# A change to a kernel

A Trainium2 kernel in Tile for eight cores. Each change is traced through the code before it is run; then its result is given, and at the end why.

## The inputs

From the reference program:

~~~python
D_MODEL = 1024
BATCH = 1
SEQ = 256
DEPTH = 2
GRID_W = 64
CTX_LEN = 256
BLOCK_Q = 128
RET_CHUNK = 128
ROPE_THETA = 10000.0
EPS = 1e-6
RET_HEADS = 8
RET_HEAD_DIM = 64
GQA_HEADS = 8
GQA_KV_HEADS = 2
GQA_HEAD_DIM = 64
GQA_GROUP = GQA_HEADS // GQA_KV_HEADS
MLA_HEADS = 8
MLA_Q_RANK = 384
MLA_KV_RANK = 256
MLA_NOPE = 64
MLA_ROPE = 32
MLA_V = 64
FFN_DIM = 2816
N_EXPERTS = 8
TOP_K = 2
EXPERT_DIM = 3584
RET_W = RET_HEADS * RET_HEAD_DIM
GQA_QW = GQA_HEADS * GQA_HEAD_DIM
GQA_KW = GQA_KV_HEADS * GQA_HEAD_DIM
L0_WIDTHS = (RET_W, RET_W, RET_W, RET_W, GQA_QW, GQA_KW, GQA_KW)
L0_IN = sum(L0_WIDTHS)
L0_SPLITS = tuple(int(v) for v in np.cumsum(L0_WIDTHS)[:-1])
L1_WIDTHS = (MLA_Q_RANK, MLA_KV_RANK, MLA_ROPE)
L1_IN = sum(L1_WIDTHS)
L1_SPLITS = tuple(int(v) for v in np.cumsum(L1_WIDTHS)[:-1])
kernel_name = "hybrid_retention_gqa_mla_moe_dit"
~~~

## The kernel

This version passes the check below. Parts that the changes do not touch are left out, as marked.

~~~python
import numpy as np
import concourse.bass as bass
from concourse import mybir
BF = mybir.dt.bfloat16
F32 = mybir.dt.float32
ACT = mybir.ActivationFunctionType
ALU = mybir.AluOpType
AX = mybir.AxisListType
GROUPS = [list(range(8))]
EPS = 1e-6
NE = 8
AXES = ("core_a", "core_b", "hbm")
# ... lines 13 to 29 left out
def rope_tables(rot_dim):
    n = 256
    row = np.repeat(np.arange(4), 64).astype(np.float32)
# ... lines 33 to 36 left out
    return (np.repeat(np.cos(ang), 2, axis=1).astype(np.float32),
            np.repeat(np.sin(ang), 2, axis=1).astype(np.float32))
def kernel(tc, ins, outs):
    nc = tc.nc
    V, S, G, T, SP = nc.vector, nc.scalar, nc.gpsimd, nc.tensor, nc.sync
    out = outs[0][0]
    cb_np, sb_np = rope_tables(64)
    cm_np, sm_np = rope_tables(32)
    cosb = nc.inline_tensor(cb_np, name="cosb")
    sinb = nc.inline_tensor(sb_np, name="sinb")
    csm = nc.inline_tensor(np.concatenate([cm_np, sm_np], axis=1), name="csm")
    ENG = [mybir.EngineType.PE, mybir.EngineType.Activation, mybir.EngineType.DVE]
    pid = SP.partition_id()
    with tc.sbuf_pool(name="sb", bufs=1) as P, \
# ... lines 51 to 62 stand in the diff
        CAP = 207 * 1024
        st = [0]
        placed = []
        ESTART = [3, 3, 3, 3, 5, 6, 7.1, 7.2]
        ESLOT = [0, 1, 2, 3, 4, 5, 0, 1]
        EBYTES = 7168 + 7168 + 8192
        for e in range(NE):
            placed.append((CAP - EBYTES * (ESLOT[e] + 1), EBYTES, ESTART[e], 7 + 0.1 * e))
        def sb(shape, dt, name, end=None):
            n = 2 if dt == BF else 4
            for x in shape[1:]:
                n *= x
            n = (n + 31) // 32 * 32
            a, b = st[0], END.get(name, 8) if end is None else end
            busy = sorted((o, m) for o, m, c, d in placed if c <= b and a <= d)
            if b <= 2:
                off = CAP - n
                for o, m in sorted(busy, key=lambda t: -(t[0] + t[1])):
                    if o < off + n and off < o + m:
                        off = o - n
                off = off // 32 * 32
            else:
                off = 0
                for o, m in busy:
                    if o < off + n and off < o + m:
                        off = o + m
            if not (0 <= off and off + n <= CAP): print("FAIL", name, n, a, b, [x for x in sorted(placed) if x[2] <= b and a <= x[3]])
            assert 0 <= off and off + n <= CAP, (name, off, n)
            placed.append((off, n, a, b))
            return P.tile(shape, dt, name=name, tag=name, offset=off)
        nt_ = [0]
        def tmp(shape, dt, name):
            nt_[0] += 1
            return sb(shape, dt, f"{name}_{nt_[0]}", end=st[0])
        bcount = [0]
        brange = [0, 8]
        def bank(dt=F32, at=None, n=1):
            if at is None:
                at = brange[0] + bcount[0] % (brange[1] - brange[0])
                bcount[0] += 1
            return PS.tile([128, n * (512 if dt == F32 else 1024)], dt, name=f"bank{at}", tag=f"bank{at}_{n}", offset=2048 * at)
        def dbg(name, ap):
            if DBG is not None:
                d = nc.dram_tensor("dbg_" + name, list(ap.shape), ap.dtype)
                nc.gpsimd.dma_start(out=d[:], in_=ap)
                DBG.append("dbg_" + name)
        def after(tile_elem, src_elem, eng=None):
            (eng or G).tensor_copy(tile_elem, src_elem)
        cc = sb([128, 2], BF, "cc")
        SP.dma_start(out=cc[:, 0:1], in_=ins["c"][0].unsqueeze(1))
        S.dma_start(out=cc[:, 1:2], in_=ins["c_ctx"][:].unsqueeze(1))
        ada0 = sb([128, 6144], BF, "ada0")
        SP.dma_start(out=ada0[:, 0:2048], in_=ins["l0_ada_w"][:, 0:2048])
        xtok = sb([64, 1024], BF, "xtok")
        SP.dma_start(out=xtok[0:32, :], in_=ins["x"][0])
        SP.dma_start(out=xtok[32:64, :], in_=ins["ctx"][0])
        lg = sb([128, 2], BF, "lg")
        for i in range(2):
            SP.dma_start(out=lg[:, i:i + 1],
                         in_=ins["l0_ret_log_decay"][i:i + 1, bass.ds(pid, 1)].broadcast_to([128, 1]))
        vst = sb([128, 128], BF, "vst")
        SP.dma_start(out=vst[0:48, :], in_=ins["l0_ada_b"].rearrange("(a p) -> a p", p=128))
        SP.dma_start(out=vst[48:96, :], in_=ins["l1_ada_b"].rearrange("(a p) -> a p", p=128))
        for i, k in enumerate(("l0_norm1_g", "l0_norm2_g", "l1_norm1_g", "l1_norm2_g")):
            SP.dma_start(out=vst[96 + 8 * i:104 + 8 * i, :], in_=ins[k].rearrange("(a p) -> a p", p=128))
        lgst = sb([5, 128], BF, "lgst")
        SP.dma_start(out=lgst[0:3, :], in_=ins["l1_q_lora_g"].rearrange("(a p) -> a p", p=128))
        SP.dma_start(out=lgst[3:5, :], in_=ins["l1_kv_lora_g"].rearrange("(a p) -> a p", p=128))
# ... lines 131 to 135 left out
        tmm = sb([128, 2, 64], F32, "tmm")
        tkr = sb([64, 64], F32, "tkr")
        rtr = sb([128, 8, 8], BF, "rtr")
        goff = {}
        def head_loads(dep):
            after(wqk[0:1, 0, 0:1], dep)
            win = ins["l0_w_in"].rearrange("(k p) n -> p k n", p=128)
# ... lines 143 to 150 left out
            SP.dma_start(out=ada0[:, 2048:6144], in_=ins["l0_ada_w"][:, 2048:6144])
            o = 0
            for k, n in (("l0_q_norm_g", 64), ("l0_k_norm_g", 64), ("l1_q_nope_g", 64), ("l1_k_nope_g", 64),
                         ("l1_q_rope_g", 32), ("l1_k_rope_g", 32)):
                SP.dma_start(out=grow[:, o:o + n], in_=ins[k][:].unsqueeze(0).broadcast_to([128, n]))
# ... lines 156 to 160 left out
        G.memset(idf[:], 1.0)
        G.affine_select(out=idf[:], in_=idf[:], pattern=[[-1, 128]], compare_op=ALU.is_equal, fill=0.0,
                        base=0, channel_multiplier=1)
        ident = sb([128, 128], BF, "ident")
        V.tensor_copy(ident[:], idf[:])
# ... lines 166 to 170 left out
        G.affine_select(out=triU[:], in_=one1[:], pattern=[[1, 128]], compare_op=ALU.is_gt, fill=0.0, base=0, channel_multiplier=-1)
        triE = sb([8, 3, 8], BF, "triE")
        G.affine_select(out=triE[:, 0:2, :], in_=one1[0:8, 0:16].rearrange("p (a e) -> p a e", a=2), pattern=[[0, 2], [1, 8]],
                        compare_op=ALU.is_gt, fill=0.0, base=0, channel_multiplier=-1)
        G.affine_select(out=triE[:, 2, :], in_=one1[0:8, 0:8], pattern=[[1, 8]],
                        compare_op=ALU.is_equal, fill=0.0, base=0, channel_multiplier=-1)
        iot = sb([128, 512], mybir.dt.float16, "iot")
        G.iota(iot[:], pattern=[[1, 512]], base=1, channel_multiplier=0, allow_small_or_imprecise_dtypes=True)
        onesd = sb([128, 128], BF, "onesd")
        V.memset(onesd[:], 1.0 / 1024)
        I32 = mybir.dt.int32
# ... lines 182 to 189 stand in the diff
                V.tensor_tensor(out=t[:], in0=y, in1=y, op=ALU.mult)
                V.scalar_tensor_tensor(t[:], t[:], -0.5, src, op0=ALU.mult, op1=ALU.mult)
                V.scalar_tensor_tensor(dst if i == 1 else y, t[:], 1.5, y, op0=ALU.add, op1=ALU.mult)
        ccf = sb([128, 2], F32, "ccf")
        V.tensor_copy(ccf[:], cc[:])
        cth = sb([128, 2], F32, "cth")
        S.activation(cth[:], ccf[:], ACT.Tanh, scale=0.5)
# ... lines 197 to 199 left out
        V.scalar_tensor_tensor(scf[:], cth[:], 1.0, ch[:], op0=ALU.add, op1=ALU.mult)
        sc = sb([128, 2, 2], BF, "sc")
        V.tensor_copy(sc[:, 0, :], scf[:])
        V.tensor_tensor(out=sc[:, 1, :], in0=scf[:], in1=sc[:, 0, :], op=ALU.subtract)
        pv = bank(BF)
        T.transpose(pv[:, 0:128], vst[:], ident[:])
        vt = sb([128, 128], F32, "vt")
        V.tensor_copy(vt[:], pv[:, 0:128])
        pl = bank(BF)
        T.transpose(pl[:, 0:5], lgst[:], ident[0:5, 0:5])
        lgn = sb([128, 5], F32, "lgn")
        V.tensor_copy(lgn[:], pl[:, 0:5])
        def ada_part(rhs, psum, w, j0, j1):
            for j in range(j0, j1):
                T.matmul(psum[:, 4 * (j - j0):4 * (j - j0) + 4], lhsT=w[:, j * 128:(j + 1) * 128],
                         rhs=rhs[:].rearrange("p z t -> p (z t)"), start=True, stop=True)
        def allgather(dst, src, pattern):
            with tc.collective(replica_groups=GROUPS, shared_outs=[dst], sems=1) as cc_:
                (recv,) = cc_.sems
                n = cc_.remote_dma_broadcast_einops(dst, src, remote_sem=recv, repeat=pattern)
                cc_.wait_inc(recv, n, acquire=[dst])
        def alltoall(dst, src, pattern):
            with tc.collective(replica_groups=GROUPS, shared_outs=[dst], sems=1) as cc_:
                (recv,) = cc_.sems
                n = cc_.remote_dma_broadcast_einops(dst, src, remote_sem=recv, rearrange=pattern)
                cc_.wait_inc(recv, n, acquire=[dst])
        def warm_pe(n, rhs, at):
            pb = bank(at=at)
            for _ in range(n):
                T.matmul(pb[:], lhsT=rhs[:, 0:128], rhs=rhs, start=True, stop=True)
        mod = [sb([128, 48, 2], F32, "mod0"), sb([128, 48, 2], F32, "mod1")]
        W = {}
        def weight_loads(dep):
            wo0 = sb([128, 8, 1024], BF, "wo0")
            after(wo0[0:1, 0, 0:1], dep)
            wo_v = ins["l0_w_out"]
            SP.dma_start(out=wo0[0:64, :, :], in_=wo_v[0:512, :].rearrange("(r p) n -> p r n", p=64))
            SP.dma_start(out=wo0[64:128, :, :], in_=wo_v[512:1024, :].rearrange("(r p) n -> p r n", p=64))
            fw13 = sb([128, 2, 8, 352], BF, "fw13")
            fw1, fw3 = fw13[:, 0], fw13[:, 1]
            SP.dma_start(out=fw1, in_=ins["l0_ffn_w1"].rearrange("(k p) n -> p k n", p=128))
            SP.dma_start(out=fw3, in_=ins["l0_ffn_w3"].rearrange("(k p) n -> p k n", p=128))
            fw2 = sb([128, 3, 1024], BF, "fw2")
            SP.dma_start(out=fw2[:, 0:2, :], in_=ins["l0_ffn_w2"][0:256, :].rearrange("(k p) n -> p k n", p=128))
            SP.dma_start(out=fw2[0:96, 2, :], in_=ins["l0_ffn_w2"][256:352, :])
            wi1 = sb([128, 8, 672], BF, "wi1")
            SP.dma_start(out=wi1[:], in_=ins["l1_w_in"].rearrange("(k p) n -> p k n", p=128))
            wuq = sb([128, 3, 96], BF, "wuq")
            SP.dma_start(out=wuq[:], in_=ins["l1_w_uq"].rearrange("(k p) n -> p k n", p=128)[:, :, bass.ds(pid * 96, 96)])
            wukv = sb([128, 2, 128], BF, "wukv")
            SP.dma_start(out=wukv[:], in_=ins["l1_w_ukv"].rearrange("(k p) n -> p k n", p=128)[:, :, bass.ds(pid * 128, 128)])
            SP.dma_start(out=tmm[:], in_=csm[:].rearrange("(t p) n -> p t n", p=128))
            SP.dma_start(out=tkr[0:32, :], in_=csm[bass.ds(pid * 32, 32), :])
            SP.dma_start(out=rtr[:], in_=ins["l1_router"].rearrange("(k p) e -> p k e", p=128))
            W.update(wo0=wo0, fw1=fw1, fw3=fw3, fw2=fw2, wi1=wi1, wuq=wuq, wukv=wukv)
        def ada_exchange(parts, tag, rhs):
# ... lines 256 to 258 left out
            for (l, w, j0, j1) in parts:
                pb = bank()
                n = 2 * (j1 - j0)
                ada_part(rhs, pb, w, j0, j1)
                V.tensor_reduce(pa[:, off:off + n].rearrange("p (j t) -> p j t", t=2),
                                pb[:, 0:2 * n].rearrange("p (j z t) -> p j t z", z=2, t=2), axis=AX.X, op=ALU.add)
# ... lines 265 to 269 left out
            allgather(pg[:], pa[:], "R p f -> S p R f")
            sm = sb([128, ncol], F32, "sm" + tag)
            V.tensor_reduce(sm[:], pg[:].rearrange("p r f -> p f r"), axis=AX.X, op=ALU.add)
            off = 0
            for (l, w, j0, j1) in parts:
                n = j1 - j0
                V.tensor_tensor(out=mod[l][:, j0:j1, :], in0=sm[:, off:off + 2 * n].rearrange("p (j t) -> p j t", t=2),
                                in1=vt[:, 48 * l + j0:48 * l + j1].unsqueeze(2).broadcast_to([128, n, 2]), op=ALU.add)
# ... lines 278 to 280 left out
        def mk_gain(l, i):
            j = 8 + 24 * i
            V.scalar_tensor_tensor(gsc[l][i][:], mod[l][:, j:j + 8, :], 1.0,
                                   vt[:, 96 + 16 * l + 8 * i:104 + 16 * l + 8 * i].unsqueeze(2).broadcast_to([128, 8, 2]),
                                   op0=ALU.add, op1=ALU.mult)
        mk_gain(0, 0)
        px = bank(BF)
        for k in range(8):
            T.transpose(px[:, k * 64:(k + 1) * 64], xtok[:, k * 128:(k + 1) * 128], ident[0:64, 0:64])
        xT = sb([128, 8, 64], F32, "xT")
        V.tensor_copy(xT[:], px[:, 0:512].rearrange("p (k t) -> p k t", t=64))
# ... lines 292 to 303 stand in the diff
            rsqrt(r[:], ms[:])
            xg = tmp([128, 8, nt], F32, "xg" + tg)
            s0 = mod[l][:, 24 * i:24 * i + 8, :]
            g0 = gsc[l][i][:]
            if nt == 64:
                v4 = lambda a: a.rearrange("p k (a t) -> p k a t", a=2)
                bc = lambda a: a.unsqueeze(3).broadcast_to([128, 8, 2, 32])
            else:
                v4 = lambda a: a
                bc = lambda a: a[:, :, 0:1].broadcast_to([128, 8, 32])
            rb = r[:].unsqueeze(1).broadcast_to([128, 8, nt])
            if gain_first:
                G.tensor_tensor(out=v4(xg[:]), in0=v4(src), in1=bc(g0), op=ALU.mult)
                V.tensor_tensor(out=xg[:], in0=xg[:], in1=rb, op=ALU.mult)
            else:
# ... lines 319 to 324 stand in the diff
        dbg("h1", hf[:])
        split(h1[:, 0], h1[:, 1], hf[:])
# ... lines 327 to 340 stand in the diff
        after(sc2[0:1, 0, 0:1], h1[0:1, 1, 7, 63:64])
        G.tensor_copy(sc2[:], sc[:])
        ada_exchange([(0, ada0, 16, 48)], "b", sc2)
        weight_loads(W["pgb"][0:1, 0, 0:1])
        wo0, fw1, fw3, fw2, wi1, wuq, wukv = (W[k] for k in ("wo0", "fw1", "fw3", "fw2", "wi1", "wuq", "wukv"))
        mk_gain(0, 1)
        lgf = sb([128, 2], F32, "lgf")
        V.tensor_copy(lgf[:], lg[:])
        dist = sb([128, 2, 256], F32, "dist")
        G.iota(dist[:], pattern=[[-128, 2], [1, 256]], base=0, channel_multiplier=-1,
# ... lines 351 to 365 left out
        V.tensor_tensor(out=dA[:], in0=dA[:], in1=t2[:], op=ALU.add)
# ... lines 367 to 369 left out
        V.tensor_tensor(out=dB[:], in0=t1[:], in1=t2[:], op=ALU.add)
# ... lines 371 to 376 left out
        for z in range(2):
            gz = growf[:, 64 * z:64 * z + 64].unsqueeze(1).broadcast_to([128, 2, 64])
# ... lines 379 to 381 left out
        def tok_lhs(hall, z, k, i):
            return hall[:, z, k].rearrange("p a r t -> p (a r t)")[:, 128 * i:128 * i + 128]
        ZK = [(z, k) for z in range(2) for k in range(8)]
# ... lines 385 to 392 left out
        rp = sb([128, 4, 2, 64], F32, "rp", end=1)
        aqT = sb([64, 512], F32, "aqT")
        akT = sb([64, 512], F32, "akT")
        pq = bank(at=7)
        ev1 = lambda a, e: a.rearrange("p z (d e) -> p z d e", e=2)[:, :, :, e]
        def scale_rows(i0, i1):
            c = slice(2 * i0, 2 * i1)
            V.tensor_scalar(qs[:, c], qs[:, c], EPS, None, op0=ALU.add)
            rsqrt(qr[:, c], qs[:, c])
            V.tensor_tensor(out=aqk[:, i0:i1], in0=rp[:, i0:i1],
                            in1=qr[:, c].rearrange("p (i z) -> p i z", z=2).unsqueeze(3).broadcast_to([128, i1 - i0, 2, 64]), op=ALU.mult)
            for i in range(i0, i1):
                T.transpose(pq[:, i * 128:(i + 1) * 128], aqk[:, i].rearrange("p z d -> p (z d)"), idf[:])
            t = slice(128 * i0, 128 * i1)
            V.tensor_copy(aqT[:, t], pq[0:64, t])
            S.copy(akT[:, t], pq[64:128, t])
        for i in range(4):
            pt = bank(at=i)
            for n, (z, k) in enumerate(ZK):
                T.matmul(pt[:, 0:320], lhsT=tok_lhs(hA, z, k, i), rhs=wtk[:, k, :], start=(n == 0), stop=(n == 15))
            V.tensor_copy(tok[:, i, :], pt[:, 0:320])
            jq = tmp([128, 64], F32, "jq")
            for z in range(2):
                S.activation(jq[:], pt[:, 128 + 64 * z:192 + 64 * z], ACT.Square, scale=0.125, accum_out=qs[:, 2 * i + z:2 * i + z + 1])
# ... lines 417 to 442 left out
        V.tensor_tensor(out=sdx[:].rearrange("p m n -> p (m n)"), in0=pA[:], in1=dA[:].rearrange("p m n -> p (m n)"), op=ALU.mult)
# ... lines 444 to 463 left out
        V.tensor_scalar(gv[:], mv[:, :, 1], EPS, None, op0=ALU.add)
# ... lines 465 to 470 left out
        V.tensor_tensor(out=cat[:, :, 0:64], in0=on[:], in1=sg[:], op=ALU.mult)
        def attend(qT, kT, vtile, nq, keys, oname, dt):
# ... lines 473 to 475 left out
            for i in range(nq):
                lo, hi = keys(i)
                pS = bank()
# ... lines 479 to 484 left out
            pO = bank()
            for i in range(nq):
                lo, hi = keys(i)
                n = hi - lo
                pT = bank(dt)
                for m in range(n):
                    T.transpose(pT[:, 128 * m:128 * m + 128], prob[:, i, 128 * m:128 * m + 128], ident[:] if dt == BF else idf[:])
                pTs = tmp([128, 512], dt, oname + "pt")
                if i % 2 == 0:
                    V.tensor_copy(pTs[:, 0:128 * n], pT[:, 0:128 * n])
                else:
                    S.copy(pTs[:, 0:128 * n], pT[:, 0:128 * n])
# ... lines 497 to 501 left out
        V.tensor_tensor(out=cat[:, :, 64:128], in0=pO[:, 0:256].rearrange("p (i d) -> p i d", d=64),
                        in1=rs[:].unsqueeze(2).broadcast_to([128, 4, 64]), op=ALU.mult)
        dbg("cat", cat[:])
        pc = bank()
        for i in range(4):
            T.transpose(pc[:, 128 * i:128 * i + 128], cat[:, i, :], idf[:])
        oS = sb([128, 2, 8, 2, 32], BF, "oS")
        for a in range(2):
            split(oS[:, 0, :, a, :], oS[:, 1, :, a, :], pc[:, 256 * a:256 * a + 256].rearrange("p (s t) -> p s t", t=32))
        oR = sb([128, 2, 8, 64], BF, "oR")
        alltoall(oR[:], oS[:].rearrange("p z s a t -> p z s (a t)"), "R p z S f -> S p z R f")
        sc3 = sb([128, 2, 2], BF, "sc3", end=1)
        after(sc3[0:1, 0, 0:1], oS[0:1, 1, 7, 1, 31:32])
        G.tensor_copy(sc3[:], sc[:])
# ... lines 516 to 519 left out
        def load_expert(dep):
            e = len(EW)
            o = CAP - EBYTES * (ESLOT[e] + 1)
            w1 = P.tile([128, 8, 448], BF, name=f"ew1_{e}", tag=f"ew1_{e}", offset=o)
            w3 = P.tile([128, 8, 448], BF, name=f"ew3_{e}", tag=f"ew3_{e}", offset=o + 7168)
            w2 = P.tile([128, 4, 1024], BF, name=f"ew2_{e}", tag=f"ew2_{e}", offset=o + 14336)
            EW.append((w1, w3, w2))
            if dep is not None:
                after(w1[0:1, 0, 0:1], dep)
            SP.dma_start(out=w1[:], in_=ins["l1_exp_w1"][e].rearrange("(k p) n -> p k n", p=128))
            SP.dma_start(out=w3[:], in_=ins["l1_exp_w3"][e].rearrange("(k p) n -> p k n", p=128))
            SP.dma_start(out=w2[:, 0:3, :], in_=ins["l1_exp_w2"][e][0:384, :].rearrange("(k p) n -> p k n", p=128))
            SP.dma_start(out=w2[:, 3, :], in_=ins["l1_exp_w2"][e][320:448, :])
        st[0] = 2
        def gate_bc(l, j, nt):
            g = mod[l][:, 8 * j:8 * j + 8, :]
            if nt == 64:
# ... lines 537 to 603 stand in the diff
        for n, (z, k) in enumerate(ZK):
            T.matmul(pl1[0:64, 0:384], lhsT=h3[:, z, k, :], rhs=wi1[:, k, 0:384], start=(n == 0), stop=(n == 15))
            T.matmul(pl2[0:64, 0:288], lhsT=h3[:, z, k, :], rhs=wi1[:, k, 384:672], start=(n == 0), stop=(n == 15))
        lss = sb([64, 3], F32, "lss")
        junk = sb([64, 384], BF, "junk")
        S.activation(junk[:, 0:384], pl1[0:64, 0:384], ACT.Square, scale=384.0 ** -0.5, accum_out=lss[:, 0:1])
        S.activation(junk[:, 0:256], pl2[0:64, 0:256], ACT.Square, scale=256.0 ** -0.5, accum_out=lss[:, 1:2])
        S.activation(junk[:, 0:32], pl2[0:64, 256:288], ACT.Square, scale=32.0 ** -0.5, accum_out=lss[:, 2:3])
        V.tensor_scalar(lss[:], lss[:], EPS, None, op0=ALU.add)
# ... lines 613 to 620 left out
        V.memset(tkr[32:64, 0:32], 1.0)
        V.memset(tkr[32:64, 32:64], 0.0)
        gkr = growf[0:64, goff["l1_k_rope_g"]:goff["l1_k_rope_g"] + 32]
        V.tensor_tensor(out=kC[:], in0=tkr[:, 0:32], in1=gkr, op=ALU.mult)
        V.tensor_tensor(out=kS[:], in0=tkr[:, 32:64], in1=gkr, op=ALU.mult)
        krn = sb([64, 2, 32], F32, "krn")
        V.scalar_tensor_tensor(krn[:, 0, :], pl2[0:64, 256:288], lr[:, 2:3], kC[:], op0=ALU.mult, op1=ALU.mult)
        V.scalar_tensor_tensor(krn[:, 1, :], pl2[0:64, 256:288], lr[:, 2:3], kS[:], op0=ALU.mult, op1=ALU.mult)
        ev = lambda a, e: a.rearrange("p (d e) -> p d e", e=2)[:, :, e]
        V.tensor_tensor(out=ev(lat[:, 704:736], 0), in0=ev(krn[:, 0, :], 0), in1=ev(krn[:, 1, :], 1), op=ALU.subtract)
        V.tensor_tensor(out=ev(lat[:, 704:736], 1), in0=ev(krn[:, 0, :], 1), in1=ev(krn[:, 1, :], 0), op=ALU.add)
        pt6 = bank()
# ... lines 633 to 665 stand in the diff
        V.tensor_copy(qro[:], pq1[:, 0:192].rearrange("p (i d) -> p i d", d=96)[:, :, 64:96])
        S.copy(nq[:, 2:6, :], pkv[:].rearrange("p (i d) -> p i d", d=128)[:, :, 0:64])
        mv1 = sb([128, 4, 64], BF, "mv1")
        S.copy(mv1[:], pkv[:].rearrange("p (i d) -> p i d", d=128)[:, :, 64:128])
        nsq = sb([128, 6, 64], F32, "nsq")
        V.tensor_tensor(out=nsq[:], in0=nq[:], in1=nq[:], op=ALU.mult)
        rsq = sb([128, 2, 32], F32, "rsq")
        V.tensor_tensor(out=rsq[:], in0=qro[:], in1=qro[:], op=ALU.mult)
        nss = sb([128, 8], F32, "nss")
        V.tensor_reduce(nss[:, 0:6], nsq[:], axis=AX.X, op=ALU.add)
        V.tensor_reduce(nss[:, 6:8], rsq[:], axis=AX.X, op=ALU.add)
        V.tensor_scalar(nss[:, 0:6], nss[:, 0:6], 1.0 / 64, EPS, op0=ALU.mult, op1=ALU.add)
        V.tensor_scalar(nss[:, 6:8], nss[:, 6:8], 1.0 / 32, EPS, op0=ALU.mult, op1=ALU.add)
# ... lines 679 to 685 left out
        V.tensor_scalar(gN[:, 0:2, :], gq.unsqueeze(1).broadcast_to([128, 2, 64]), sc96, None, op0=ALU.mult)
        V.tensor_copy(gN[:, 2:6, :], gk.unsqueeze(1).broadcast_to([128, 4, 64]))
        qC = sb([128, 2, 32], F32, "qC")
        qS = sb([128, 2, 32], F32, "qS")
        grb = gr.unsqueeze(1).broadcast_to([128, 2, 32])
        V.scalar_tensor_tensor(qC[:], tmm[:, :, 0:32], sc96, grb, op0=ALU.mult, op1=ALU.mult)
        V.scalar_tensor_tensor(qS[:], tmm[:, :, 32:64], sc96, grb, op0=ALU.mult, op1=ALU.mult)
        V.tensor_tensor(out=nq[:], in0=nq[:], in1=nr[:, 0:6].unsqueeze(2).broadcast_to([128, 6, 64]), op=ALU.mult)
        qcat = sb([128, 2, 96], F32, "qcat")
        kn = sb([128, 4, 64], F32, "kn")
        V.tensor_tensor(out=qcat[:, :, 0:64], in0=nq[:, 0:2, :], in1=gN[:, 0:2, :], op=ALU.mult)
        V.tensor_tensor(out=kn[:], in0=nq[:, 2:6, :], in1=gN[:, 2:6, :], op=ALU.mult)
        V.tensor_tensor(out=qro[:], in0=qro[:], in1=nr[:, 6:8].unsqueeze(2).broadcast_to([128, 2, 32]), op=ALU.mult)
        qrs = sb([128, 2, 32], F32, "qrs")
        V.tensor_tensor(out=qrs[:], in0=qro[:], in1=qS[:], op=ALU.mult)
        V.tensor_tensor(out=qro[:], in0=qro[:], in1=qC[:], op=ALU.mult)
        e2 = lambda a, e: a.rearrange("p i (d e) -> p i d e", e=2)[:, :, :, e]
        V.tensor_tensor(out=e2(qcat[:, :, 64:96], 0), in0=e2(qro[:], 0), in1=e2(qrs[:], 1), op=ALU.subtract)
        V.tensor_tensor(out=e2(qcat[:, :, 64:96], 1), in0=e2(qro[:], 1), in1=e2(qrs[:], 0), op=ALU.add)
        pqt = bank()
        for i in range(2):
            T.transpose(pqt[0:96, 128 * i:128 * i + 128], qcat[:, i, :], idf[:])
        pkt = bank()
        for i in range(4):
            T.transpose(pkt[0:64, 128 * i:128 * i + 128], kn[:, i, :], idf[:])
        mqT = sb([96, 256], F32, "mqT")
# ... lines 712 to 744 stand in the diff
        for k in range(8):
            T.transpose(ptk[0:32, 128 * k:128 * k + 128], h4[:, k, :], ident[:])
        hK = sb([32, 1024], BF, "hK", end=6)
        V.tensor_copy(hK[:], ptk[0:32, :])
        hT = sb([128, 2, 1024], BF, "hT", end=7)
        with tc.collective(replica_groups=GROUPS, shared_outs=[hT[:]], sems=2) as cc_:
            for z in range(2):
                n = cc_.remote_dma_broadcast_einops(hT[:, z, :], hK[16 * z:16 * z + 16, :], remote_sem=cc_.sems[z],
                                                    repeat="R p f -> S (R p) f")
            for z in range(2):
                cc_.wait_inc(cc_.sems[z], n, acquire=[hT[:, z, :]])
        brange[:] = [4, 8]
        rtf = sb([128, 8, 8], F32, "rtf")
        V.tensor_copy(rtf[:], rtr[:])
        plg = bank()
        for k in range(8):
            T.matmul(plg[0:32, 0:8], lhsT=h4f[:, k, :], rhs=rtf[:, k, :], start=(k == 0), stop=(k == 7))
# ... lines 762 to 769 left out
        G.iota(io8[:], pattern=[[1, 8]], base=0, channel_multiplier=0, allow_small_or_imprecise_dtypes=True)
        dm = sb([32, 1], F32, "dm")
        V.tensor_tensor(out=dm[:], in0=mx8[:, 1:2], in1=mx8[:, 0:1], op=ALU.subtract)
        w2_ = sb([32, 2], F32, "w2_")
        S.activation(w2_[:, 1:2], dm[:], ACT.Exp)
        V.tensor_scalar(w2_[:, 0:1], w2_[:, 1:2], 1.0, None, op0=ALU.add)
        V.reciprocal(w2_[:, 0:1], w2_[:, 0:1])
        V.tensor_tensor(out=w2_[:, 1:2], in0=w2_[:, 1:2], in1=w2_[:, 0:1], op=ALU.mult)
# ... lines 778 to 780 left out
        gm = sb([32, 2, 8], F32, "gm", end=6)
        V.tensor_tensor(out=gm[:, 0, :], in0=ga[:, 0, :], in1=ga[:, 1, :], op=ALU.add)
        mk2 = sb([32, 8], F32, "mk2", end=6)
        V.tensor_scalar(mk2[:], io8[:], ixf[:, 0:1], None, op0=ALU.is_equal)
        V.scalar_tensor_tensor(gm[:, 1, :], io8[:], ixf[:, 1:2], mk2[:], op0=ALU.is_equal, op1=ALU.add)
        warm = sb([32, 1], F32, "warm", end=6)
        S.activation(warm[:], dm[:], ACT.Silu)
        gA = sb([128, 2, 2, 8], F32, "gA", end=7.3)
        with tc.collective(replica_groups=GROUPS, shared_outs=[gA[:]], sems=2) as cc_:
            for z in range(2):
                n = cc_.remote_dma_broadcast_einops(gA[:, z].rearrange("p a e -> p (a e)"),
                                                    gm[16 * z:16 * z + 16].rearrange("p a e -> p (a e)"), remote_sem=cc_.sems[z],
                                                    repeat="R p f -> S (R p) f")
            for z in range(2):
                cc_.wait_inc(cc_.sems[z], n, acquire=[gA[:, z]])
        pu = [bank(at=f) for f in range(4)]
        pgy = [bank(at=4, n=2), bank(at=6, n=2)]
        for f in range(4):
            V.memset(pu[f][:], 0.0)
        S.copy(pgy[0][:], zero1[:].broadcast_to([128, 1024]))
        S.copy(pgy[1][:], zero1[:].broadcast_to([128, 1024]))
        st[0] = 7
        mkb = sb([128, 2, 8], BF, "mkb", end=7)
# ... lines 804 to 807 left out
        cntB = sb([8, 128], BF, "cntB", end=7)
        V.tensor_copy(cntB[:], pc8[0:8, 0:1].broadcast_to([8, 128]))
# ... lines 810 to 815 left out
        oi = sb([1, 16], I32, "oi", end=7)
        V.tensor_copy(oi[:, 0:8], poff[0:1, 0:8])
        V.tensor_scalar(oi[:, 8:16], poff[0:1, 8:16], 1.0, None, op0=ALU.max)
        pm1 = sb([128, 2, 8], F32, "pm1", end=7.3)
        V.scalar_tensor_tensor(pm1[:], pps[:, 0:16].rearrange("p (z e) -> p z e", z=2), 1.0, gA[:, :, 1, :], op0=ALU.add, op1=ALU.mult)
        s1 = sb([128, 2], F32, "s1_", end=7.3)
        s2 = sb([128, 2], F32, "s2_", end=7.3)
        V.tensor_reduce(s2[:], pm1[:], axis=AX.X, op=ALU.max)
        V.tensor_reduce(s1[:], pm1[:], axis=AX.X, op=ALU.add)
        V.tensor_tensor(out=s1[:], in0=s1[:], in1=s2[:], op=ALU.subtract)
# ... lines 826 to 879 left out
        py = pgy
# ... lines 881 to 921 left out
        st[0] = 8
# ... lines 923 to 933 left out
        for k2 in range(4):
            pt = bank(at=4 + k2)
            for k in (2 * k2, 2 * k2 + 1):
# ... lines 937 to 939 left out
                src = pt[:, 256 * (k % 2):256 * (k % 2) + 256].rearrange("p (z s t) -> p s z t", z=2, t=16)
# ... lines 941 to 950 left out
        V.tensor_tensor(out=xo[:], in0=pyz[:, 0:256].rearrange("p (k t) -> p k t", t=32), in1=gate_bc(1, 5, 32), op=ALU.mult)
        xob = sb([128, 8, 32], BF, "xob")
        V.tensor_tensor(out=xob[:], in0=xo[:], in1=x3[:], op=ALU.add)
# ... lines 954 to 960 left out
        SP.dma_start(out=out.rearrange("(r t) d -> t r d", t=32), in_=xall[:])
~~~

## The check

Each version is built for the chip and then run in the instruction-level simulator with its race detector on. The run must end, and the outputs must be finite and agree with the reference within bounds. A version can fail by a data race, a semaphore race, a deadlock, NaN or inf, wrong values, a read of memory that it has not written, or a refusal by the build. The simulator fills memory that was never written with NaN and refuses most reads of bytes that still belong to an earlier tile. Tile gives a tile its slot at its first write; tiles of one tag take their slots in the order in which the code first writes them, while other ready work may be reordered; a deadlock over slots is found when the kernel is built.

## Change 1, to the kernel above

~~~diff
--- before.py
+++ after.py
@@ -51,12 +51,12 @@
          tc.psum_pool(name="ps", bufs=1) as PS, \
          tc.manual_schedule(engines={mybir.EngineType.SP}):
         END = {"cc": 0, "xtok": 0, "vst": 0, "lgst": 0, "ada0": 1, "ada1": 1, "wqk": 1, "wtk": 1, "lg": 1, "grow": 1, "tcb": 1, "tsb": 1,
-               "tmm": 5, "tkr": 4, "rtr": 6, "wo0": 2, "fw13": 3, "fw2": 3, "wi1": 4, "wuq": 5, "wukv": 5, "wo1": 6,
+               "tmm": 5, "tkr": 4, "rtr": 6, "wo0": 2, "fw13": 3, "fw2": 3.5, "wi1": 4, "wuq": 5, "wukv": 5, "wo1": 6,
                "ccf": 0, "cth": 0, "ch": 0, "scf": 0, "sc": 1, "vt": 1, "lgn": 4, "paa": 0, "pab": 1, "pac": 1, "pgc": 1, "smc": 1, "pga": 0, "pgb": 1, "sma": 0, "smb": 1,
                "xT": 2, "hf": 0, "h1": 1, "hA": 1, "lgf": 1, "dist": 1, "dA": 1, "dB": 1, "dt1": 1, "dt2": 1, "lg256": 1, "lgn1": 1,
                "tC": 1, "tS": 1, "growf": 5, "rqT": 1, "rkT": 1, "tok": 1, "sg": 1, "qs": 1, "qr": 1, "qn": 1, "qb": 1,
                "aqk": 1, "aqT": 1, "akT": 1, "sdx": 1, "sdc": 1, "cat": 1, "st6": 1, "mv": 1, "gv": 1, "grs": 1, "on": 1,
-               "ganm": 1, "gap": 1, "gas": 1, "gar": 1, "oS": 1, "oR": 2, "x1": 4, "h2": 2, "hf2": 2, "hB": 3, "fa": 3, "fs": 3.5, "fr": 4,
+               "ganm": 1, "gap": 1, "gas": 1, "gar": 1, "oS": 1, "oR": 2, "x1": 4, "h2": 2, "hf2": 2, "hB": 3, "fa": 3.5, "fs": 3.5, "fr": 4,
                "x2": 6, "h3": 4, "hf3": 4, "lss": 4, "junk": 4, "lr": 4, "lat": 4, "kC": 4, "kS": 4, "krn": 4, "latf": 4, "latT": 5, "lA": 5,
                "nq": 5, "qro": 5, "mv1": 5, "nsq": 5, "rsq": 5, "nss": 5, "nr": 5, "gN": 5, "qC": 5, "qS": 5, "qcat": 5, "kn": 5, "qrs": 5,
                "mqT": 5, "mkT": 5, "manm": 5, "map": 5, "mas": 5, "mar": 5, "mo": 5, "moS": 6, "moR": 6, "h4f": 6, "h4": 6}
@@ -182,8 +182,7 @@
         def rsqrt(dst, src):
             shp = list(src.shape)
             yi = tmp(shp, I32, "yi")
-            V.tensor_scalar(yi[:], src.bitcast(I32), 1, None, op0=ALU.logical_shift_right)
-            V.tensor_scalar(yi[:], yi[:], -1.0, float(0x5f375a86), op0=ALU.mult, op1=ALU.add)
+            V.tensor_scalar(yi[:], src.bitcast(I32), -0.5, float(0x5f375a86), op0=ALU.mult, op1=ALU.add)
             y = yi[:].bitcast(F32)
             t = tmp(shp, F32, "yt")
             for i in range(2):
@@ -292,12 +291,13 @@
         def split(hi, lo, src):
             S.copy(hi, src)
             V.tensor_tensor(out=lo, in0=src, in1=hi, op=ALU.subtract)
-        def norm_mod(dst, src, l, i, nt, tg, gain_first=True):
-            sq = tmp([128, 8, nt], BF, "sq" + tg)
-            S.activation(sq[:], src, ACT.Square)
-            pm = bank()
-            for k in range(8):
-                T.matmul(pm[:, 0:nt], lhsT=onesd[:], rhs=sq[:, k, :], start=(k == 0), stop=(k == 7))
+        def norm_mod(dst, src, l, i, nt, tg, gain_first=True, pm=None):
+            if pm is None:
+                sq = tmp([128, 8, nt], BF, "sq" + tg)
+                S.activation(sq[:], src, ACT.Square)
+                pm = bank()
+                for k in range(8):
+                    T.matmul(pm[:, 0:nt], lhsT=onesd[:], rhs=sq[:, k, :], start=(k == 0), stop=(k == 7))
             ms = tmp([128, nt], F32, "ms" + tg)
             V.tensor_scalar(ms[:], pm[:, 0:nt], EPS, None, op0=ALU.add)
             r = tmp([128, nt], F32, "r" + tg)
@@ -319,6 +319,16 @@
                 V.tensor_tensor(out=xg[:], in0=src, in1=rb, op=ALU.mult)
                 V.tensor_tensor(out=v4(xg[:]), in0=v4(xg[:]), in1=bc(g0), op=ALU.mult)
             V.tensor_tensor(out=v4(dst), in0=v4(xg[:]), in1=bc(s0), op=ALU.add)
+        def residual(dst, psum, prev, gate, nt, sq, pm, k0, k1):
+            d, p, g = dst[:, k0:k1, :], psum[:, nt * k0:nt * k1], gate[:, k0:k1]
+            if nt == 64:
+                V.tensor_tensor(out=d.rearrange("p k (a t) -> p k a t", a=2), in0=p.rearrange("p (k a t) -> p k a t", a=2, t=32), in1=g, op=ALU.mult)
+            else:
+                V.tensor_tensor(out=d, in0=p.rearrange("p (k t) -> p k t", t=nt), in1=g, op=ALU.mult)
+            V.tensor_tensor(out=d, in0=d, in1=prev[:, k0:k1, :], op=ALU.add)
+            S.activation(sq[:, k0:k1, :], d, ACT.Square)
+            for k in range(k0, k1):
+                T.matmul(pm[:, 0:nt], lhsT=onesd[:], rhs=sq[:, k, :], start=(k == 0), stop=(k == 7))
         hf = sb([128, 8, 64], F32, "hf")
         h1 = sb([128, 2, 8, 64], BF, "h1")
         norm_mod(hf[:], xT[:], 0, 0, 64, "a", False)
@@ -327,14 +337,14 @@
         ada1 = sb([128, 6144], BF, "ada1")
         hA = sb([128, 2, 8, 2, 8, 32], BF, "hA")
         with tc.collective(replica_groups=GROUPS, shared_outs=[hA[:]], sems=4) as cc_:
-            for z in range(2):
-                for a in range(2):
+            for a in range(2):
+                for z in range(2):
                     n = cc_.remote_dma_broadcast_einops(hA[:, z, :, a], h1[:, z, :, 32 * a:32 * a + 32], remote_sem=cc_.sems[2 * z + a],
                                                         repeat="R p k t -> S p k R t")
             after(ada1[0:1, 0:1], h1[0:1, 1, 7, 63:64])
             SP.dma_start(out=ada1[:], in_=ins["l1_ada_w"][:])
-            for z in range(2):
-                for a in range(2):
+            for a in range(2):
+                for z in range(2):
                     cc_.wait_inc(cc_.sems[2 * z + a], n, acquire=[hA[:, z, :, a]])
         st[0] = 1
         sc2 = sb([128, 2, 2], BF, "sc2", end=1)
@@ -537,67 +547,83 @@
                 return g.unsqueeze(3).broadcast_to([128, 8, 2, 32])
             return g[:, :, 0:1].broadcast_to([128, 8, 32])
         v4 = lambda a: a.rearrange("p k (a t) -> p k a t", a=2)
-        pw = bank()
+        x1 = sb([128, 8, 64], F32, "x1")
+        sq1 = sb([128, 8, 64], BF, "sq1", end=2)
+        pw = bank(at=0)
+        pm2 = bank(at=1)
         for j in range(8):
             for r in range(8):
                 for z in range(2):
                     T.matmul(pw[:, 64 * j:64 * j + 64], lhsT=wo0[:, r, 128 * j:128 * j + 128], rhs=oR[:, z, r, :],
                              start=(r == 0 and z == 0), stop=(r == 7 and z == 1))
-        x1 = sb([128, 8, 64], F32, "x1")
-        V.tensor_tensor(out=v4(x1[:]), in0=pw[:].rearrange("p (k a t) -> p k a t", a=2, t=32), in1=gate_bc(0, 2, 64), op=ALU.mult)
-        V.tensor_tensor(out=x1[:], in0=x1[:], in1=xT[:], op=ALU.add)
+            if j % 4 == 3:
+                residual(x1, pw, xT, gate_bc(0, 2, 64), 64, sq1, pm2, j - 3, j + 1)
         dbg("x1", x1[:])
         h2 = sb([128, 2, 8, 64], BF, "h2")
         hf2 = sb([128, 8, 64], F32, "hf2")
-        norm_mod(hf2[:], x1[:], 0, 1, 64, "b")
+        norm_mod(hf2[:], x1[:], 0, 1, 64, "b", pm=pm2)
         split(h2[:, 0], h2[:, 1], hf2[:])
-        hB = sb([128, 8, 2, 8, 64], BF, "hB")
-        allgather(hB[:].rearrange("p r z k t -> p r (z k t)"), h2[:].rearrange("p z k t -> p (z k t)"), "R p f -> S p R f")
+        hB = [sb([128, 8, 8, 64], BF, f"hB{z}", end=3) for z in range(2)]
+        with tc.collective(replica_groups=GROUPS, shared_outs=[h[:] for h in hB], sems=2) as cc_:
+            for z in range(2):
+                n = cc_.remote_dma_broadcast_einops(hB[z][:].rearrange("p r k t -> p r (k t)"), h2[:, z].rearrange("p k t -> p (k t)"),
+                                                    remote_sem=cc_.sems[z], repeat="R p f -> S p R f")
+            for z in range(2):
+                cc_.wait_inc(cc_.sems[z], n, acquire=[hB[z][:]])
         st[0] = 3
         for _ in range(4):
-            load_expert(hB[0:1, 0, 0, 0, 0:1])
+            load_expert(hB[1][0:1, 0, 0, 0:1])
         fa = sb([128, 2, 3, 512], BF, "fa")
         for f, (f0, fn) in enumerate(((0, 128), (128, 128), (256, 96))):
             p1 = bank()
             p3 = bank()
-            for n, (z, k) in enumerate(ZK):
-                T.matmul(p1[0:fn, :], lhsT=fw1[:, k, f0:f0 + fn], rhs=hB[:, :, z, k, :], start=(n == 0), stop=(n == 15))
-            for n, (z, k) in enumerate(ZK):
-                T.matmul(p3[0:fn, :], lhsT=fw3[:, k, f0:f0 + fn], rhs=hB[:, :, z, k, :], start=(n == 0), stop=(n == 15))
+            for z in range(2):
+                for pp_, fw in ((p1, fw1), (p3, fw3)):
+                    for k in range(8):
+                        T.matmul(pp_[0:fn, :], lhsT=fw[:, k, f0:f0 + fn], rhs=hB[z][:, :, k, :], start=(z == 0 and k == 0),
+                                 stop=(z == 1 and k == 7))
             th = tmp([128, 512], F32, "th")
             S.activation(th[0:fn, :], p1[0:fn, :], ACT.Tanh, scale=0.5)
             V.scalar_tensor_tensor(th[0:fn, :], th[0:fn, :], 1.0, p1[0:fn, :], op0=ALU.add, op1=ALU.mult)
             V.tensor_tensor(out=th[0:fn, :], in0=th[0:fn, :], in1=p3[0:fn, :], op=ALU.mult)
             S.copy(fa[0:fn, 0, f, :], th[0:fn, :])
             G.tensor_tensor(out=fa[0:fn, 1, f, :], in0=th[0:fn, :], in1=fa[0:fn, 0, f, :], op=ALU.subtract)
-        fs = sb([128, 8, 2, 8, 64], BF, "fs")
-        for j in range(8):
-            pf = bank()
-            for f, fn in enumerate((128, 128, 96)):
+        V.tensor_scalar(mod[0][:, 40:48, :], mod[0][:, 40:48, :], 0.5, None, op0=ALU.mult)
+        st[0] = 3.5
+        fs = [sb([128, 8, 2, 2, 64], BF, f"fs{p}", end=3.5) for p in range(4)]
+        fr = [sb([128, 8, 2, 2, 64], BF, f"fr{p}", end=4) for p in range(4)]
+        x2 = sb([128, 8, 64], F32, "x2")
+        fl3 = lambda a: a.rearrange("p r z k t -> p r (z k t)")
+        with tc.collective(replica_groups=GROUPS, shared_outs=[f[:] for f in fr], sems=4) as cc_:
+            for p in range(4):
+                for j in (2 * p, 2 * p + 1):
+                    pf = bank(at=4 + j % 4)
+                    for f, fn in enumerate((128, 128, 96)):
+                        for z in range(2):
+                            T.matmul(pf[:], lhsT=fw2[0:fn, f, 128 * j:128 * j + 128], rhs=fa[0:fn, z, f, :],
+                                     start=(f == 0 and z == 0), stop=(f == 2 and z == 1))
+                    split(fs[p][:, :, 0, j % 2, :], fs[p][:, :, 1, j % 2, :], pf[:].rearrange("p (s t) -> p s t", t=64))
+                n = cc_.remote_dma_broadcast_einops(fl3(fr[p][:]), fl3(fs[p][:]), remote_sem=cc_.sems[p], rearrange="R p S f -> S p R f")
+                if p > 0:
+                    cc_.wait_inc(cc_.sems[p - 1], n, acquire=[fr[p - 1][:]])
+            cc_.wait_inc(cc_.sems[3], n, acquire=[fr[3][:]])
+        pz = bank(at=0)
+        pm3 = bank(at=1)
+        sq2 = sb([128, 8, 64], BF, "sq2", end=4)
+        for p in range(4):
+            for r in range(8):
                 for z in range(2):
-                    T.matmul(pf[:], lhsT=fw2[0:fn, f, 128 * j:128 * j + 128], rhs=fa[0:fn, z, f, :],
-                             start=(f == 0 and z == 0), stop=(f == 2 and z == 1))
-            split(fs[:, :, 0, j, :], fs[:, :, 1, j, :], pf[:].rearrange("p (s t) -> p s t", t=64))
-        st[0] = 3.5
-        fr = sb([128, 8, 2, 8, 64], BF, "fr")
-        alltoall(fr[:].rearrange("p r z k t -> p r (z k t)"), fs[:].rearrange("p r z k t -> p r (z k t)"), "R p S f -> S p R f")
-        wo1 = sb([64, 8, 1024], BF, "wo1")
-        after(wo1[0:1, 0, 0:1], fr[0:1, 0, 0, 0, 0:1])
-        SP.dma_start(out=wo1[:], in_=ins["l1_w_out"].rearrange("(r p) n -> p r n", p=64))
-        pz = bank()
-        for r in range(8):
-            for z in range(2):
-                T.matmul(pz[:], lhsT=ident[:], rhs=fr[:, r, z].rearrange("p k t -> p (k t)"), start=(r == 0 and z == 0),
-                         stop=(r == 7 and z == 1))
-        V.tensor_scalar(mod[0][:, 40:48, :], mod[0][:, 40:48, :], 0.5, None, op0=ALU.mult)
-        x2 = sb([128, 8, 64], F32, "x2")
-        V.tensor_tensor(out=v4(x2[:]), in0=pz[:].rearrange("p (k a t) -> p k a t", a=2, t=32), in1=gate_bc(0, 5, 64), op=ALU.mult)
-        V.tensor_tensor(out=x2[:], in0=x2[:], in1=x1[:], op=ALU.add)
+                    T.matmul(pz[:, 128 * p:128 * p + 128], lhsT=ident[:], rhs=fr[p][:, r, z].rearrange("p k t -> p (k t)"),
+                             start=(r == 0 and z == 0), stop=(r == 7 and z == 1))
+            residual(x2, pz, x1, gate_bc(0, 5, 64), 64, sq2, pm3, 2 * p, 2 * p + 2)
         dbg("x2", x2[:])
         st[0] = 4
+        wo1 = sb([128, 4, 1024], BF, "wo1")
+        after(wo1[0:1, 0, 0:1], fr[3][0:1, 0, 0, 0, 0:1])
+        SP.dma_start(out=wo1[:], in_=ins["l1_w_out"].rearrange("(r p) n -> p r n", p=128))
         h3 = sb([128, 2, 8, 64], BF, "h3")
         hf3 = sb([128, 8, 64], F32, "hf3")
-        norm_mod(hf3[:], x2[:], 1, 0, 64, "c")
+        norm_mod(hf3[:], x2[:], 1, 0, 64, "c", pm=pm3)
         split(h3[:, 0], h3[:, 1], hf3[:])
         pl1 = bank()
         pl2 = bank()
@@ -633,33 +659,47 @@
         for k in range(6):
             T.transpose(pt6[:, 64 * k:64 * k + 64], lat[:, 128 * k:128 * k + 128], idf[0:64, 0:64])
         latf = sb([128, 6, 64], F32, "latf")
-        V.tensor_tensor(out=latf[:, 0:5, :], in0=pt6[:, 0:320].rearrange("p (k t) -> p k t", t=64),
-                        in1=lgn[:].unsqueeze(2).broadcast_to([128, 5, 64]), op=ALU.mult)
-        V.tensor_copy(latf[:, 5, :], pt6[:, 320:384])
-        latT = sb([128, 2, 6, 64], BF, "latT")
-        split(latT[:, 0], latT[:, 1], latf[:])
-        dbg("latT", latf[:])
-        lA = sb([128, 2, 6, 2, 8, 32], BF, "lA")
-        with tc.collective(replica_groups=GROUPS, shared_outs=[lA[:]], sems=2) as cc_:
-            for z in range(2):
-                n = cc_.remote_dma_broadcast_einops(lA[:, z], latT[:, z].rearrange("p k (a t) -> p k a t", a=2), remote_sem=cc_.sems[z],
+        lq = sb([128, 2, 3, 32], BF, "lq", end=5)
+        lkv = sb([128, 2, 2, 64], BF, "lkv", end=5)
+        lkr = sb([96, 2, 64], BF, "lkr", end=5)
+        gl = lambda k0, k1, n: lgn[:, k0:k1].unsqueeze(2).broadcast_to([128, k1 - k0, n])
+        p3v = lambda k0, k1: pt6[:, 64 * k0:64 * k1].rearrange("p (k t) -> p k t", t=64)
+        V.tensor_tensor(out=latf[:, 3:5, :], in0=p3v(3, 5), in1=gl(3, 5, 64), op=ALU.mult)
+        split(lkv[:, 0], lkv[:, 1], latf[:, 3:5, :])
+        V.tensor_tensor(out=latf[:, 0:3, 0:32], in0=p3v(0, 3)[:, :, 0:32], in1=gl(0, 3, 32), op=ALU.mult)
+        split(lq[:, 0], lq[:, 1], latf[:, 0:3, 0:32])
+        split(lkr[64:96, 0], lkr[64:96, 1], pt6[64:96, 320:384])
+        lA = sb([128, 2, 2, 2, 8, 32], BF, "lA")
+        lQ = sb([128, 2, 3, 8, 32], BF, "lQ", end=5)
+        lK = sb([96, 2, 2, 8, 32], BF, "lK", end=5)
+        with tc.collective(replica_groups=GROUPS, shared_outs=[lA[:], lQ[:], lK[:]], sems=4) as cc_:
+            for z in range(2):
+                n = cc_.remote_dma_broadcast_einops(lA[:, z], lkv[:, z].rearrange("p k (a t) -> p k a t", a=2), remote_sem=cc_.sems[z],
                                                     repeat="R p k a t -> S p k a R t")
+            n = cc_.remote_dma_broadcast_einops(lQ[:].rearrange("p z k r t -> p (z k) r t"), lq[:].rearrange("p z k t -> p (z k) t"),
+                                                remote_sem=cc_.sems[2], repeat="R p k t -> S p k R t")
+            n = cc_.remote_dma_broadcast_einops(lK[64:96].rearrange("p z a r t -> p (z a) r t"),
+                                                lkr[64:96].rearrange("p z (a t) -> p (z a) t", a=2),
+                                                remote_sem=cc_.sems[3], repeat="R p k t -> S p k R t")
             for z in range(2):
                 cc_.wait_inc(cc_.sems[z], n, acquire=[lA[:, z]])
+            cc_.wait_inc(cc_.sems[2], n, acquire=[lQ[:]])
+            cc_.wait_inc(cc_.sems[3], n, acquire=[lK[64:96]])
         st[0] = 5
         load_expert(lA[0:1, 0, 0, 0, 0, 0:1])
+        fl = lambda a: a.rearrange("p a r t -> p (a r t)")
+        pkv = bank()
+        for i in range(4):
+            for z in range(2):
+                for k in range(2):
+                    T.matmul(pkv[:, 128 * i:128 * i + 128], lhsT=fl(lA[:, z, k])[:, 128 * i:128 * i + 128], rhs=wukv[:, k, :],
+                             start=(k == 0 and z == 0), stop=(k == 1 and z == 1))
         pq1 = bank()
         for i in range(2):
             for z in range(2):
                 for k in range(3):
-                    T.matmul(pq1[:, 96 * i:96 * i + 96], lhsT=tok_lhs(lA, z, k, i), rhs=wuq[:, k, :],
-                             start=(k == 0 and z == 0), stop=(k == 2 and z == 1))
-        pkv = bank()
-        for i in range(4):
-            for z in range(2):
-                for k in range(2):
-                    T.matmul(pkv[:, 128 * i:128 * i + 128], lhsT=tok_lhs(lA, z, 3 + k, i), rhs=wukv[:, k, :],
-                             start=(k == 0 and z == 0), stop=(k == 1 and z == 1))
+                    T.matmul(pq1[:, 96 * i:96 * i + 96], lhsT=lQ[:, z, k].rearrange("p r t -> p (r t)")[:, 128 * i:128 * i + 128],
+                             rhs=wuq[:, k, :], start=(k == 0 and z == 0), stop=(k == 2 and z == 1))
         nq = sb([128, 6, 64], F32, "nq")
         qro = sb([128, 2, 32], F32, "qro")
         V.tensor_copy(nq[:, 0:2, :], pq1[:, 0:192].rearrange("p (i d) -> p i d", d=96)[:, :, 0:64])
@@ -712,33 +752,34 @@
         V.tensor_copy(mqT[:], pqt[0:96, 0:256])
         mkT = sb([96, 512], F32, "mkT")
         S.copy(mkT[0:64, :], pkt[0:64, 0:512])
-        fl = lambda a: a.rearrange("p a r t -> p (a r t)")
-        G.tensor_tensor(out=mkT[64:96, :], in0=fl(lA[64:96, 0, 5]), in1=fl(lA[64:96, 1, 5]), op=ALU.add)
+        G.tensor_tensor(out=mkT[64:96, :], in0=fl(lK[64:96, 0]), in1=fl(lK[64:96, 1]), op=ALU.add)
         pO1, rs1 = attend(lambda i: mqT[:, 128 * i:128 * i + 128], mkT, mv1, 2, lambda i: (0, 4), "ma", BF)
-        mo = sb([128, 2, 64], BF, "mo")
-        V.tensor_tensor(out=mo[:], in0=pO1[:, 0:128].rearrange("p (i d) -> p i d", d=64),
-                        in1=rs1[:].unsqueeze(2).broadcast_to([128, 2, 64]), op=ALU.mult)
-        dbg("mo", mo[:])
+        mo = sb([128, 2, 2, 64], BF, "mo")
+        V.tensor_tensor(out=mo[:], in0=pO1[:, 0:128].rearrange("p (i d) -> p i d", d=64).unsqueeze(2).broadcast_to([128, 2, 2, 64]),
+                        in1=rs1[:].unsqueeze(2).unsqueeze(3).broadcast_to([128, 2, 2, 64]), op=ALU.mult)
         pmo = bank(BF)
         for i in range(2):
-            T.transpose(pmo[0:64, 128 * i:128 * i + 128], mo[:, i, :], ident[:])
-        moS = sb([64, 8, 32], BF, "moS")
-        V.tensor_copy(moS[:], pmo[0:64, 0:256].rearrange("p (s t) -> p s t", t=32))
+            T.transpose(pmo[:, 128 * i:128 * i + 128], mo[:, i].rearrange("p u d -> p (u d)"), ident[:])
+        moS = sb([128, 8, 32], BF, "moS")
+        V.tensor_copy(moS[:], pmo[:, 0:256].rearrange("p (s t) -> p s t", t=32))
         st[0] = 6
-        moR = sb([64, 8, 32], BF, "moR")
+        moR = sb([128, 8, 32], BF, "moR")
         alltoall(moR[:], moS[:], "R p S f -> S p R f")
         load_expert(moR[0:1, 0, 0:1])
+        x3 = sb([128, 8, 32], F32, "x3")
+        sq3 = sb([128, 8, 32], BF, "sq3", end=6)
         pw1 = bank()
+        pm4 = bank()
         for j in range(8):
             for r in range(8):
-                T.matmul(pw1[:, 32 * j:32 * j + 32], lhsT=wo1[:, r, 128 * j:128 * j + 128], rhs=moR[:, r, :],
+                h = slice(64 * (r % 2), 64 * (r % 2) + 64)
+                T.matmul(pw1[:, 32 * j:32 * j + 32], lhsT=wo1[h, r // 2, 128 * j:128 * j + 128], rhs=moR[h, r, :],
                          start=(r == 0), stop=(r == 7))
-        x3 = sb([128, 8, 32], F32, "x3")
-        V.tensor_tensor(out=x3[:], in0=pw1[:, 0:256].rearrange("p (k t) -> p k t", t=32), in1=gate_bc(1, 2, 32), op=ALU.mult)
-        V.tensor_tensor(out=x3[:], in0=x3[:], in1=x2[:, :, 0:32], op=ALU.add)
+            if j % 4 == 3:
+                residual(x3, pw1, x2[:, :, 0:32], gate_bc(1, 2, 32), 32, sq3, pm4, j - 3, j + 1)
         dbg("x3", x3[:])
         h4f = sb([128, 8, 32], F32, "h4f")
-        norm_mod(h4f[:], x3[:], 1, 1, 32, "d")
+        norm_mod(h4f[:], x3[:], 1, 1, 32, "d", pm=pm4)
         h4 = sb([128, 8, 32], BF, "h4")
         V.tensor_copy(h4[:], h4f[:])
         ptk = bank(BF)
~~~

### Trace

1. Hunks in order.
 - END table: `fw2` and `fa` now live to 3.5.
 - `rsqrt`: shift and multiply become one multiply-add on the int view.
 - `norm_mod` gains `pm`, which skips its squares and ones-matmuls.
 - New `residual` computes gate, add, square and ones-matmul for chunks k0 to k1.
 - `hA`: send and wait loops are reordered; semaphore `2*z+a` is unchanged.
 - Output projection: `pw` at bank 0, `pm2` at bank 1, new `sq1`.
 - `hB` splits into two tiles with two semaphores; the w1/w3 loops go z-major.
 - `fs`/`fr` split into four, with four semaphores and banks 4 to 7; `wo1` moves to stage 4 as [128,4,1024].
 - `pz` at bank 0, `pm3` at bank 1.
 - Latents split into `lq`, `lkv`, `lkr` and `lQ`, `lA`, `lK`.
 - `mo` is doubled in a free dimension, `moS` and `moR` to 128 partitions; `pw1` contracts by halves; new `pm4`.

2. `yi[:], src.bitcast(I32), -0.5, float(0x5f375a86)`: does losing the shift ruin the seed? The Trainium skill says the vector ALU is fp32 and integers are exact only below 2^24. Bits near 2^30 round by up to about 64 units, a relative change near 1e-5 in the seed. Two Newton steps follow. The seed is magic minus half the bits, as before. Harmless.

3. `residual` on `pw`. j=3 triggers k 0..4: `p` is `psum[:, 0:256]`, viewed as [128,4,2,32], with `g` the [128,4,2,32] slice of the gate. j=7 gives columns 256:512. One PSUM input, one SBUF input; legal. `sq[:, 0:4]` is written before its four matmuls into `pm[:, 0:64]`, start at k=0 only. The second call adds k 4..8 and stops at 7. Do the `pw` groups for j=4..7, each with start, clear the bits of `pm2`? They clear bank 0 only; `pm2` is bank 1. Vector reads of bank 0 meet matmul writes of j=4 in the same tile, and Tile serialises same-bank accesses of two engines. `norm_mod` then reads `pm[:, 0:nt]` after the stop. That closes.

4. `pw1 = bank()` and `pm4 = bank()` take consecutive counts, so distinct banks. The explicit `at=0`, `at=1` tiles do not advance the counter; a later `bank()` on bank 0 or 1 is written after the old tile's last read, which never depends on the newer one. No slot cycle.

5. `hA` reorder: sends (0,0),(1,0),(0,1),(1,1) use semaphores 0,2,1,3, and the waits use the same index with the matching slice. Nothing crosses.

6. `hB[z]`: send z writes [128,8,512] with semaphore z. The w1/w3 loop: z=0 runs p1 for eight k (start at k=0), then p3; z=1 ends both at k=7. Two groups are open at once, but `p1 = bank()` and `p3 = bank()` are different banks. `rhs=hB[z][:, :, k, :]` is [128,8,64], 512 columns. The expert dep reads `hB[1]`, which was acquired. Fine.

7. `fs[p]`, p=0: j=0,1, banks 4,5, written at `j % 2` 0 and 1, then sent on semaphore 0. p=1: j=2,3, banks 6,7, send, then wait on semaphore 0. p=3: j=6,7, wait on 2, then on 3. Every core sends p before it waits on p-1, so no cross-core cycle. `n` comes from equal-shaped sends. `fa` and `fw2` are read in stage 3.5, and their END entries now say 3.5. `fs` and `fr` total 16384 bytes each as before, and `wo1` leaves this stage; space does not grow dangerously.

8. `pz[:, 128 * p:...]`: p=0 covers k 0,1; each group starts and stops before the next start in the bank. `residual(..., 2p, 2p+2)`: start at k=0, stop at k=7. The 0.5 factor on `mod[0][:, 40:48]` now precedes `gate_bc(0, 5, 64)`, the same slice. Values hold.

9. Latents. `lat[:, 704:736]` lies in transpose chunk k=5 (640..768), partitions 64..96, columns 320:384: that is `pt6[64:96, 320:384]`. `split` reads PSUM and writes `lkr` on the same partitions. `latf` is written only at [3:5] and [0:3, 0:32], and only those are read. `lK` is written and read only at 64:96. `lQ` keeps 32 tokens per rank, so 256 columns; i=0,1 covers them. `wukv` index k is 0,1 against `lA[:, z, k]`. Correct.

10. The four latent waits use the last `n`, from the `lK` send over 32 partitions, while `lA` covers 128. Could the counts differ? The printed code does not show how `n` is formed, nor does the Trainium skill say. A full DMA increment is 16 whatever the shape, so equality is likely. Left as a small risk.

11. `mo` [128,2,2,64] has three free dimensions with step 0 on u; the transpose of [128,128] gives d on partitions 0..63 and again on 64..127. `moS`, `moR` follow. `wo1` "(r p)" with p=128: head r has rows 64r, so chunk r//2, partition 64*(r%2). `lhsT=wo1[h, r // 2, ...]` and `rhs=moR[h, r, :]` agree in start partition. The sum is right if the adds happen in turn.

12. Do they happen in turn? For j=0: r=0 contracts partitions 0..63, r=1 contracts 64..127, r=2 0..63 again, all into `pw1[:, 0:32]`. The row tile follows from the operands' start partition, so the 64-row matmuls alternate between row tiles 0 and 64. The Trainium skill states that matmuls on different row tiles run concurrently, and that two TensorE writes from different row tiles into one bank and quadrant at the same time raise the PSUM collision error, or give silently wrong sums. It puts that synchronisation on software.

13. What orders r=0 with r=1? Both are on the tensor queue, so Tile leaves queue order only, which does not hold across row tiles. No wait stands between them: the loop has nothing but `T.matmul`, and `residual` comes only at j=3 and 7. One tile, `pw1`, holds both. So 64 matmuls alternate row tiles in one bank and all four quadrants. The older form kept every head at partitions 0..63, one row tile. The suspicion stays open as a fault.

14. Remaining: does `wo1` [128,4,1024] precede its use? Its marker copy depends on `fr[3]`, then the DMA fills all 128 partitions; `pw1` reads it in stage 6, END 6. `sq3` and `x3` are written before they are read. Nothing further.

15. Weighing. The arithmetic, shapes, semaphores and spans close. The fault met is the unsynchronised accumulation of two row tiles into `pw1`, present on every schedule. What keeps a pass possible is that a checker which treats the tensor queue as ordered would see right sums. The forecast is a PSUM bank conflict in the `pw1` loop.

Verdict before the run: it fails with a data race (chance of passing: 40 in 100).

### Result

The version failed with a data race.

~~~text
concourse.bass_interp.WorkerRaceCondition: Worker process crashed during simulation: 1 (exit code 1), 2 (exit code 1), 3 (exit code 1), 4 (exit code 1), 6 (exit code 1), 7 (exit code 1), 8 (exit code 1)
Worker 1 raised bass_rust.PsumBankConflict: PSUM bank conflict (core 0): PE WRITE(bank0_1511) and the earlier PE WRITE(bank0_1511) both use PSUM bank 0, partitions 0-31, and nothing orders them: the earlier instruction is PE instruction #1316 and engine PE is only synchronized with PE instructions through #1314. PSUM collision: two Tensor Engine matmuls from different row tiles (stationary operands at SBUF partitions 0 and 64, tiling mode 64x128) write the same PSUM bank quadrant (partitions 0-127 and 0-127) without ordering. The PE array runs different row tiles of one tiling mode concurrentl [cut]
Prior Instruction I-1513 :  PE Matmult wait:S[DMAHW1_88]>=96 out=[dt.float32@bank0_1511_set:[[512, 128], [1, 32]]] in=[dt.bfloat16@moR_1496_set:[[256, 64], [1, 32]], dt.bfloat16@wo1_1238_set:[[4096, 64], [1, 128]]] start_tensor_calc=True stop_tensor_calc=False tile_size=(64, 128) tile_position=(0, 0) ldweights=False  layer=timed_kernel
Current Instruction I-1514 :  PE Matmult out=[dt.float32@bank0_1511_set:[[512, 128], [1, 32]]] in=[dt.bfloat16@moR_1496_set+16416:[[256, 64], [1, 32]], dt.bfloat16@wo1_1238_set+262144:[[4096, 64], [1, 128]]] start_tensor_calc=False stop_tensor_calc=False tile_size=(64, 128) tile_position=(64, 0) ldweights=False  layer=timed_kernel
Prior Instruction Traceback:
File "kernel.py", line 776, in kernel
T.matmul(pw1[:, 32 * j:32 * j + 32], lhsT=wo1[h, r // 2, 128 * j:128 * j + 128], rhs=moR[h, r, :],
~~~

## Trying a fix

Steps 12 and 13 found it: I-1513 (`tile_position=(0, 0)`, r=0) and I-1514 (`tile_position=(64, 0)`, r=1) both write `pw1`, bank0_1511, unordered. Packing even heads below partition 64 and odd heads above gives 128-row matmuls, one row tile, and keeps the packed `wo1`.

~~~diff
--- before.py
+++ after.py
@@ -767,4 +767,8 @@
         alltoall(moR[:], moS[:], "R p S f -> S p R f")
         load_expert(moR[0:1, 0, 0:1])
+        moP = sb([128, 4, 32], BF, "moP", end=6)
+        for u in range(2):
+            h = slice(64 * u, 64 * u + 64)
+            V.tensor_copy(moP[h, :, :], moR[h, :, :].rearrange("p (c u) t -> p c u t", u=2)[:, :, u, :])
         x3 = sb([128, 8, 32], F32, "x3")
         sq3 = sb([128, 8, 32], BF, "sq3", end=6)
@@ -772,8 +776,7 @@
         pm4 = bank()
         for j in range(8):
-            for r in range(8):
-                h = slice(64 * (r % 2), 64 * (r % 2) + 64)
-                T.matmul(pw1[:, 32 * j:32 * j + 32], lhsT=wo1[h, r // 2, 128 * j:128 * j + 128], rhs=moR[h, r, :],
-                         start=(r == 0), stop=(r == 7))
+            for c in range(4):
+                T.matmul(pw1[:, 32 * j:32 * j + 32], lhsT=wo1[:, c, 128 * j:128 * j + 128], rhs=moP[:, c, :],
+                         start=(c == 0), stop=(c == 3))
             if j % 4 == 3:
                 residual(x3, pw1, x2[:, :, 0:32], gate_bc(1, 2, 32), 32, sq3, pm4, j - 3, j + 1)
~~~

Row 64u+d of `wo1` chunk c belongs to head 2c+u, and `moP` holds that head there, so four 128-row matmuls give the same sum as eight 64-row ones. Every write of `pw1` now comes from the whole array. `moP` adds 256 bytes per partition in stage 6, which may shift later offsets. The copies wait for `moR` and keep their partitions. A second fault after this point, hidden so far, is the main risk. Chance of passing: 84 in 100.

The patched version passed the check.

The run confirms the cause and shows no second fault in the check; the patched version was not run on a chip. It cures the fault: each matmul into `pw1` contracts 128 partitions. It gives up only the contraction by halves, and the matmuls now wait for two vector copies into `moP`; the doubled `moS` and `moR` and the packed `wo1` stay. The printed code shows no other place to mend.

## Why change 1 failed

The deciding rule is the Trainium skill's, and the simulator applies it: two TensorE writes from different row tiles of one tiling mode into one bank and quadrant must be ordered by software, and Tile adds nothing to queue order. Before the change all heads contracted partitions 0 to 63, which kept one row tile. A chip would be harmed: the skill reports error 1004 from 4 fp32 columns per matmul up, and these write 32.

The trace in hindsight. The forecast was right. Steps 12 and 13 decided it, from the operands' start partitions and the absence of any wait.

Step 4 holds: `bank()` advances the counter only when `at` is None, and both printed ranges, `[0, 8]` and `[4, 8]`, have more than one bank, so consecutive counts give distinct banks. `pw1` does not clash with `pm4`; the fault lies within `pw1` alone.

The reuse of one `n` in steps 7 and 10 is sound, though the printed code does not show it: a `rearrange=` or `repeat=` send raises each receiver's semaphore by the same count whatever its shape, so the risk left in step 10 was none. Step 7's ground against a cross-core cycle is loose: as called here, `wait_inc` itself holds no engine, and later accesses of the acquired tile wait for the count. The patched version keeps those waits, so the check accepted them.

Step 7's "space does not grow dangerously" rests on no sum over the whole pool. Step 11 is loose on `mo`: the step of 0 on u is in the operands that are read, while `mo` itself is written densely. The simulator does track row tiles, which settles the doubt in step 15.

To carry over. When a matmul's contraction is split over partition halves or quarters, compare the start partitions of successive stationary operands: if they differ, the matmuls are of one tiling mode and the outputs share a PSUM bank and quadrant, queue order on the tensor engine does not order the writes.
